# A change to a kernel

A Trainium2 kernel in Tile. Each change is traced through the code before it is run; then its result is given, and at the end why.

## The reference

~~~python
import numpy as np
def setup_inputs():
    batch, n_heads, seq_t, seq_s, channels = 8, 12, 512, 512, 64
    return {
        "x": np.random.randn(batch, n_heads, seq_t, channels).astype(np.float32),
        "y": np.random.randn(batch, n_heads, seq_s, channels).astype(np.float32),
    }
def reference(x: np.ndarray, y: np.ndarray) -> np.ndarray:
    return np.einsum('bhtc,bhsc->bhts', x, y).astype(np.float32)
import numpy as _np_drawn
_drawn = setup_inputs
def setup_inputs():
    _np_drawn.random.seed(105514959)
    return _drawn()
~~~

## The kernel

This version passes the check below.

~~~python
from contextlib import ExitStack
import concourse.bass as bass
import concourse.tile as tile
from concourse import bass_utils, mybir
from concourse._compat import with_exitstack
@with_exitstack
def kernel_body(
    ctx: ExitStack,
    tc: tile.TileContext,
    x: bass.AP,
    y: bass.AP,
    out: bass.AP,
):
    nc = tc.nc
    B, H, T, C = x.shape
    _, _, S, _ = y.shape
    P = 128
    G = 16
    Q = P // G
    R = T // Q
    NG = B * H // G
    NH = 2 * NG
    V = G // 4
    K = 8
    E = R // K
    D = 32
    SLOTS = 5
    TURNS = NH // 2
    SPLIT = V * NH - 2 * V + 1
    GROUP = 4
    MANY = 2
    BANKS = MANY * K + 2
    BEHIND = {SPLIT: range(3), SPLIT + 4: range(3, 5)}
    APART = ((32, 4, 0), (33, 4, 8), (52, 11, 16), (53, 11, 38))
    REST = 60
    FIFTH = 16
    fp32 = mybir.dt.float32
    bf16 = mybir.dt.bfloat16
    u32 = mybir.dt.uint32
    COPY = mybir.ActivationFunctionType.Copy
    assert C == 2 * D and S == T and R == 2 * D and Q * V == D
    xv = x.rearrange("b h t c -> (b h t c)").rearrange("(g p n) -> g p n", p=P, n=R * C)
    yv = y.rearrange("b h t c -> (b h t c)").rearrange("(g p n) -> g p n", p=P, n=R * C)
    ov = out.rearrange("b h t s -> (b h t s)").rearrange(
        "(o u h q n) -> o h q u n", u=2, h=V, q=Q * E, n=K * S
    )
    wide = out.rearrange("b h t s -> (b h t s)").rearrange(
        "(o u g q n) -> o g q u n", u=2, g=V // 2, q=Q * E, n=2 * K * S
    )
    LONG = range(2 * V, V * NH - 2)
    LATE = (5, 6, 1, 2, 3, 4, 5, 6, 0, 1, 2, 3, 4, 5, 6, 0, 1, 2, 3, 4)
    sb = ctx.enter_context(tc.tile_pool(name="sb", bufs=1))
    ps = ctx.enter_context(tc.tile_pool(name="ps", bufs=1, space=bass.MemoryType.PSUM))
    slot_row = sb.tile([P, SLOTS * K * S], fp32, name="slots")
    slots = [slot_row[:, i * K * S:(i + 1) * K * S] for i in range(SLOTS)]
    keep = sb.tile([P, (NG - 1) * R * D + (2 * NG - 1) * R // 2 * D], u32, name="keep")
    xks = [
        keep[:, i * R * D:(i + 1) * R * D].bitcast(bf16).rearrange("p (r c) -> p r c", c=C)
        for i in range(NG - 1)
    ]
    y_places = [
        keep[:, (2 * (NG - 1) + i) * R // 2 * D:(2 * (NG - 1) + i + 1) * R // 2 * D]
        for i in range(2 * NG - 1)
    ]
    ybs = [y_places[:NG - 1], y_places[NG - 1:]]
    late_row = keep[:, (2 * NG - 1) * R // 2 * D:(2 * NG - 1) * R // 2 * D + 2 * K * S].bitcast(fp32)
    slots += [late_row[:, i * K * S:(i + 1) * K * S] for i in range(2)]
    under_late = {SLOTS: [("yb", 0, b, ch) for b in range(1, NG - 1) for ch in range(2)],
                  SLOTS + 1: [("yb", 1, b, ch) for b in range(NG - 2) for ch in range(2)]}
    spare = sb.tile([P, 2, 5 * D // 2], fp32, name="spare")
    xbs = [sb.tile([P, K * E * D], u32, name=f"xb{half}") for half in range(2)]
    xTs = [sb.tile([P, K * D * E], u32, name=f"xT{i}") for i in range(2)]
    yTs = [sb.tile([P, D * R // 2], u32, name=f"yT{i}") for i in range(2)]
    pms = [ps.tile([P, 4, S], fp32, name=f"pm{i}") for i in range(2)]
    engines = {"act": nc.scalar, "dve": nc.vector, "pool": nc.gpsimd, "pe": nc.tensor, "sp": nc.sync}
    sems, ticks, known, snaps, writer, readers = {}, {}, {e: {} for e in engines}, {}, {}, {}
    def need(name, points, known_by=None, held=None):
        best = {}
        for p, v in points:
            if known[name].get(p, 0) < v:
                best[p] = max(best.get(p, 0), v)
        for p, v in list(best.items()):
            if any(snaps[q, w].get(p, 0) >= v for q, w in best.items() if q != p):
                del best[p]
        if known_by is not None:
            assert all(p in dict(known_by) and v <= dict(known_by)[p] for p, v in best.items())
        for p, v in best.items():
            if held is not None:
                held.append((p, v))
            elif known_by is None:
                engines[name].wait_ge(sems[p], v)
            known[name][p] = v
            for q, w in snaps[p, v].items():
                known[name][q] = max(known[name].get(q, 0), w)
    lanes = {"act": ("act", "ev0", "ev1"), "dve": ("dve", "tr")}
    def emit(name, make, reads=(), writes=(), dma=None, lane=None, known_by=None, held=None):
        points = [writer[r] for r in (*reads, *writes) if r in writer]
        points += [v for w in writes for v in readers.get(w, ())]
        if name == "pool" and name in ticks:
            points.append((name, ticks[name]))
        need(name, points, known_by, held)
        p, step = (lane or name, V if lane == "tr" else 1) if dma is None else (f"dma{dma}", 16)
        if p not in sems:
            sems[p] = tc.alloc_semaphore(p)
        if held is not None:
            held.append(make)
        elif make is not None:
            make().then_inc(sems[p], step)
        at = (p, ticks.get(p, 0) + step)
        ticks[p] = at[1]
        snaps[at] = {**known[name], p: at[1]}
        if dma is None:
            for q in lanes.get(name, (name,)):
                snaps[at][q] = ticks.get(q, 0)
        for r in reads:
            readers.setdefault(r, []).append(at)
        for w in writes:
            writer[w], readers[w] = at, []
    made_slots, loaded, held = [], {}, {}
    in_front = ["dve", "pool", "dve", "act"]
    def copy(name, dst, src, reads, writes):
        emit(
            name,
            lambda: nc.scalar.activation(dst, src, COPY)
            if name == "act"
            else engines[name].tensor_copy(dst, src),
            reads,
            writes,
        )
    def both(i):
        return [("slot", i, 0), ("slot", i, 1)]
    def place(o):
        if o < V * NH - len(LATE):
            return (2 * NG + o + 1) % SLOTS
        return LATE[o - V * NH]
    def slot():
        n = len(made_slots)
        made_slots.append(place(n - 2 * NG))
        return made_slots[-1]
    def load(n):
        i = loaded[n] = slot()
        emit(
            "sp",
            lambda: nc.sync.dma_start(slots[i], (yv if n % 2 else xv)[n // 2]),
            writes=both(i),
            dma=i,
        )
    def compress(n):
        i = loaded.pop(n)
        g = n // 2
        if n % 2 == 0:
            xk = g % (NG - 1)
            dst = xks[xk].rearrange("p r c -> p (r c)")
            copy("act", dst, slots[i], both(i), [("xk", xk)])
            return
        ys = slots[i].rearrange("p (r c) -> p r c", c=C)
        for half in range(2):
            b = g % (NG - 1 + half)
            yv2 = ybs[half][b].bitcast(bf16).rearrange("p (j c w) -> p j w c", j=R // 2, w=2)
            for ch in range(2):
                copy(
                    in_front[2 * half + ch],
                    yv2[ch * 64:(ch + 1) * 64],
                    ys[half * 64:(half + 1) * 64, :, ch * D:(ch + 1) * D].rearrange(
                        "p (j w) c -> p j w c", w=2
                    ),
                    both(i),
                    [("yb", half, b, ch)],
                )
    def rows_together(i):
        return K if i == SPLIT // V else 2 * K
    def mix(i, name, part):
        g, half = divmod(i, 2)
        ch, u = divmod(part, 2)
        lo = half * 64 + u * D
        xk = g % (NG - 1)
        rows = rows_together(i)
        xv2 = xbs[half].bitcast(bf16).rearrange("p (k e c u) -> p k e c u", k=rows, c=D, u=2)
        copy(
            name,
            xv2[part * D:(part + 1) * D, :, :, :, u],
            xks[xk][lo:lo + D, :, ch * D:(ch + 1) * D].rearrange("p (e k) c -> p k e c", k=rows),
            [("xk", xk)],
            [("xb", half, part)],
        )
    def transposes(i):
        g, half = divmod(i, 2)
        b = g % (NG - 1 + half)
        rows = rows_together(i)
        emit(
            "dve",
            lambda: nc.vector.transpose(
                xTs[half].rearrange("p (k r e) -> p k e r", k=rows, r=D),
                xbs[half].rearrange("p (k e c) -> p k e c", k=rows, c=D),
            ),
            [("xb", half, part) for part in range(4)],
            [("xT", half)],
        )
        emit(
            "dve",
            lambda: nc.vector.transpose(
                yTs[half].rearrange("p (r j) -> p j r", r=D),
                ybs[half][b].rearrange("p (j c) -> p j c", c=D),
            ),
            [("yb", half, b, ch) for ch in range(2)],
            [("yT", half)],
            lane="tr",
        )
    def products(o, k):
        i, half, pm = o // V, o // V % 2, k // 4
        emit("pe", None, [("xT", half), ("yT", half)], [("pm", pm)],
             known_by=[(f"ev{pm}", o + 1), ("tr", (i + 1) * V)])
    def four(j, pm, split):
        half, h = divmod(j, V)
        yT = yTs[half].bitcast(bf16)
        for b in range(4):
            if split:
                xT = xTs[half].bitcast(bf16).rearrange("p (k h m) -> p k h m", k=K, h=V)
                last = nc.tensor.matmul(
                    pms[pm][:, b, :], xT[:, 4 * pm + b, h, :], yT[:, h * S:(h + 1) * S],
                    start=True, stop=True,
                )
                continue
            xT = xTs[half].bitcast(bf16).rearrange("p (k h m) -> p k h m", k=2 * K, h=V)
            for i in range(2):
                at = h // 2 * 2 + i
                last = nc.tensor.matmul(
                    pms[pm][i * 64:(i + 1) * 64, b, :], xT[:, h % 2 * K + 4 * pm + b, at, :],
                    yT[:, at * S:(at + 1) * S],
                    start=True, stop=True,
                )
        return last
    def all_products():
        with nc.tensor.Fori(2 * V, 2 * V * TURNS + 1, 2 * V) as t:
            counts = [nc.tensor.snap(t - i) for i in range(2 * V - 1, 0, -1)] + [t]
            def tile(j, split=False):
                if j % V == 0:
                    nc.tensor.wait_ge(sems["tr"], counts[j + V - 1])
                for pm in range(2):
                    nc.tensor.wait_ge(sems[f"ev{pm}"], counts[j])
                    four(j, pm, split).then_inc(sems["pe"], 1)
            def behind(o):
                for step in held[o]:
                    if callable(step):
                        step().then_inc(sems["pe"], 1)
                    else:
                        nc.tensor.wait_ge(sems[step[0]], step[1])
            with nc.tensor.If(t == 2 * V * TURNS):
                for j in range(V):
                    tile(j, True)
                    if j == SPLIT % V:
                        behind(SPLIT)
            with nc.tensor.If(t < 2 * V * TURNS):
                for j in range(V):
                    tile(j)
            for j in range(V, 2 * V):
                tile(j)
                if j == (SPLIT + V) % (2 * V):
                    with nc.tensor.If(t == 2 * V * TURNS):
                        behind(SPLIT + V)
    kept = keep[:, :BANKS * S].bitcast(fp32)
    runs = kept[:, :MANY * K * S].rearrange("p (j n) -> p j n", j=MANY)
    picked = keep[:, (3 * NG + 1) * R // 2 * D:].bitcast(bf16)[:, :BANKS * 96].rearrange("p (b m) -> p b m", b=BANKS)
    def pick():
        half, h = divmod(SPLIT % (2 * V), V)
        xT = xTs[half].bitcast(bf16).rearrange("p (k h q u) -> p k h q u", k=K, h=V, u=2)[:, :, h, :, 0]
        under = [("yb", 1, NG - 2, ch) for ch in range(2)]
        for at, (p, many, first) in enumerate(APART):
            emit(
                "dve",
                lambda: nc.vector.tensor_copy(
                    picked[:, :MANY * K, p:p + 4 * many - 3:4].rearrange("p (j k) e -> p j k e", j=MANY),
                    xT[:, :, first:first + MANY * many].rearrange("p k (j e) -> p j k e", j=MANY),
                ),
                [("xT", half)],
                [("picked", at)] + (under if at == 0 else []),
            )
        for u, rows in enumerate((slice(REST, None), slice(FIFTH + 1, FIFTH + 4))):
            xT = xTs[half].bitcast(bf16).rearrange("p (k h q u) -> p k h q u", k=K, h=V, u=2)[:, :, h, :, u]
            units = 4 * len(range(*rows.indices(4 * 16)))
            emit(
                "dve",
                lambda: nc.vector.tensor_copy(
                    picked[:, MANY * K:, 32 + u::4][:, :, :units].rearrange("p b (r c) -> p b r c", c=4),
                    xT[:, :, rows].rearrange("p (c b) r -> p b r c", b=2),
                ),
                [("xT", half)],
                [("picked", len(APART) + u)],
            )
    def pieces(o):
        half, h = divmod(SPLIT % (2 * V), V)
        yT = yTs[half].bitcast(bf16)
        held[o] = []
        for g in BEHIND[o]:
            pm = (g - BEHIND[o][0]) % 2
            banks = range(g * GROUP, min(BANKS, (g + 1) * GROUP))
            def make(banks=banks, pm=pm):
                for b, bank in enumerate(banks):
                    last = nc.tensor.matmul(
                        pms[pm][:96, b, :], picked[:, bank, :], yT[:, h * S:(h + 1) * S],
                        start=True, stop=True,
                    )
                return last
            emit(
                "pe", make, [("picked", at) for at in range(len(APART) + 2)] + [("yT", half)],
                [("pm", pm)], held=held[o],
            )
            copy(
                "act" if pm else "dve", kept[:96, banks[0] * S:(banks[-1] + 1) * S],
                pms[pm].rearrange("p j s -> p (j s)")[:96, :len(banks) * S],
                [("pm", pm)], [("xk", g)],
            )
        need("pe", [v for pm in range(2) for v in readers[("pm", pm)]], held=held[o])
    def step(at):
        to = spare[0:17:4, :, at * D // 2:(at + 1) * D // 2]
        emit(
            "pool",
            lambda: nc.gpsimd.dma_start(to, xv[0, 0:5].rearrange("p (a b c) -> p a b c", a=2, c=D)[:, :, 0, :D // 2]),
            dma="side",
        )
    def send():
        dst, dst1 = (ov[SPLIT // V, SPLIT % V][:, u] for u in range(2))
        for p, many, first in APART:
            name = "sp" if many == 4 else "pool"
            if first == APART[-1][2]:
                step(4)
            emit(
                name,
                lambda: engines[name].dma_start(
                    dst[first:first + MANY * many].rearrange("(j e) n -> e j n", j=MANY),
                    runs[p:p + 4 * many - 3:4],
                ),
                reads=[("xk", g) for g in range(NG - 1)],
                dma=made_slots[-1] if name == "sp" else "side",
            )
        for to, src in (
            (dst[REST:], kept[32:93:4, MANY * K * S:]),
            (dst1[FIFTH + 1:FIFTH + 4], kept[33:78:4, MANY * K * S:]),
        ):
            to = to.rearrange("r (c n) -> (r c) n", c=4)
            emit(
                "sp",
                lambda: nc.sync.dma_start(to, src),
                reads=[("xk", g) for g in range(NG - 1)],
                dma=made_slots[-1],
            )
    def store(o, s):
        i, h = divmod(o, V)
        to, src = ov[i, h], slots[s]
        if i != SPLIT // V:
            second = h % 2
            to = wide[i, h // 2][:, :, second * K * S:(second + 1) * K * S]
            one = place(o - second)
            if o in LONG and place(o - second + 1) == one + 1 != SLOTS:
                if second or o < V * NH - 4 * V:
                    need("sp", [writer[at] for at in both(s)])
                if second:
                    row, at = (slot_row, one) if one < SLOTS else (late_row, 0)
                    to, src = wide[i, h // 2], row[:, at * K * S:(at + 2) * K * S]
                    emit("sp", lambda: nc.sync.dma_start(to, src), reads=both(s - 1) + both(s), dma=s)
                return
        if o == SPLIT:
            to = to[:, 1]
            emit("sp", lambda: nc.sync.dma_start(to[::4], src[1::8]), reads=both(s), dma=s)
            for c in range(1, 4):
                emit("sp", lambda: nc.sync.dma_start(to[c:FIFTH:4], src[2 * c + 1:2 * FIFTH:8]), reads=both(s), dma=s)
                emit(
                    "pool",
                    lambda: nc.gpsimd.dma_start(to[FIFTH + 4 + c::4], src[2 * FIFTH + 9 + 2 * c::8]),
                    reads=both(s),
                    dma="side",
                )
                step(c)
            return
        emit("sp", lambda: nc.sync.dma_start(to, src), reads=both(s), dma=s)
    def result(o, s):
        for k in range(0, K, 4):
            pm = k // 4
            products(o, k)
            emit(
                "act",
                lambda: nc.scalar.activation(
                    slots[s][:, k * S:(k + 4) * S], pms[pm].rearrange("p j s -> p (j s)"), COPY
                ),
                [("pm", pm)],
                [("slot", s, pm)] + under_late.pop(s, []) * (pm == 0),
                lane=f"ev{pm}",
            )
        if o < V * NH - 1:
            store(o, s)
    def prepare(i):
        if i < NH:
            transposes(i)
        if i + 1 < NH:
            for part in range(4):
                mix(i + 1, "dve", part)
    with tc.tile_critical(sync_engine=mybir.EngineType.Pool) as work:
        for at in range(2):
            sems[f"ev{at}"] = tc.alloc_semaphore(f"ev{at}")
            ticks[f"ev{at}"] = 1
            nc.scalar.sem_inc(sems[f"ev{at}"], 1)
        for g in range(SLOTS):
            load(g)
        step(0)
        for half, name in enumerate(("dve", "pool")):
            emit(
                name,
                lambda: engines[name].memset(xbs[half], 0.0),
                writes=[("xb", half, part) for part in range(4)],
            )
        front = []
        for n in range(2 * NG):
            if n == 11:
                result(3, slot())
            compress(n)
            mix(n // 4, "pool", n % 4)
            if n == 4:
                transposes(0)
            if n < 5:
                load(n + SLOTS)
            elif n in (6, 8):
                load(n // 2 + 7)
            elif n < 10:
                front.append(slot())
            if n > 7 and n < 11:
                result(n - 8, front[n - 8])
            if n == 9:
                transposes(1)
        prepare(2)
        for o in range(V, V * NH):
            result(o, slot())
            if o in BEHIND:
                pieces(o)
            if o == max(BEHIND):
                send()
            if o % V == V - 1:
                prepare(o // V + 2)
            if o == SPLIT - V - 1:
                pick()
        all_products()
    with tc.tile_critical() as rest:
        need("dve", [(p, ticks[p]) for p in ("dmaside", *(f"dma{i}" for i in range(len(slots))))])
    tc.add_manual_dep(
        rest, work.name,
        mybir.DependencyInfo(mybir.DependencyClass.NoSync, mybir.DependencyReason.DATA),
        reason="the transfers are awaited behind the work",
    )
    last = nc.sync.dma_start(wide[NH - 1, V // 2 - 1][:, :, K * S:], slots[made_slots[-1]])
    tc.add_manual_dep(
        last.ins, rest.name,
        mybir.DependencyInfo(mybir.DependencyClass.NoSync, mybir.DependencyReason.DATA),
        reason="the other transfers are awaited while the last store runs",
    )
_INS = ['x', 'y']
_OUTS = [((8, 12, 512, 512), 'float32')]
def kernel(**inputs):
    import numpy as _np
    import concourse.bacc as _bacc
    import concourse.tile as _tile
    from concourse import mybir as _mybir
    from concourse.bass_utils import run_bass_kernel_spmd as _run
    nc = _bacc.Bacc("TRN2", target_bir_lowering=False, num_devices=1)
    arrays, args = {}, []
    for name in _INS:
        a = _np.ascontiguousarray(inputs[name])
        if a.dtype.kind in "iu":
            a = a.astype(_np.int64)
        arrays[f"in_{name}_dram"] = a
        args.append(nc.dram_tensor(f"in_{name}_dram", a.shape, _mybir.dt.from_np(a.dtype), kind="ExternalInput").ap())
    for i, (shape, dtype) in enumerate(_OUTS):
        dt = _mybir.dt.from_np(_np.dtype(dtype))
        args.append(nc.dram_tensor(f"out_{i}_dram", shape, dt, kind="ExternalOutput").ap())
    with _tile.TileContext(nc) as tc:
        kernel_body(tc, *args)
    r = _run(nc, [arrays], core_ids=[0])
    got = tuple(r.results[0][f"out_{i}_dram"] for i in range(len(_OUTS)))
    return got[0]
~~~

## The check

Each version is built for the chip and then run in the instruction-level simulator with its race detector on. The run must end, and the outputs must be finite and agree with the reference within bounds. A version can fail by a data race, a semaphore race, a deadlock, NaN or inf, wrong values, a read of memory that it has not written, or a refusal by the build. The simulator fills memory that was never written with NaN and refuses most reads of bytes that still belong to an earlier tile. Tile gives a tile its slot at its first write; tiles of one tag take their slots in the order in which the code first writes them, while other ready work may be reordered; a deadlock over slots is found when the kernel is built.

## Change 1, to the kernel above

~~~diff
--- before.py
+++ after.py
@@ -31,9 +31,11 @@
     MANY = 2
     BANKS = MANY * K + 2
     BEHIND = {SPLIT: range(3), SPLIT + 4: range(3, 5)}
-    APART = ((32, 4, 0), (33, 4, 8), (52, 11, 16), (53, 11, 38))
+    APART = [(p + 2 * u, many, first, u) for u in range(2)
+             for p, many, first in ((32, 4, 0), (33, 4, 8), (52, 11, 16), (53, 11, 38))]
     REST = 60
-    FIFTH = 16
+    EARLY = 33
+    UNITS = ((0, 0, 10), (0, 10, 16), (1, 0, 12), (1, 12, 16))
     fp32 = mybir.dt.float32
     bf16 = mybir.dt.bfloat16
     u32 = mybir.dt.uint32
@@ -48,7 +50,7 @@
         "(o u g q n) -> o g q u n", u=2, g=V // 2, q=Q * E, n=2 * K * S
     )
     LONG = range(2 * V, V * NH - 2)
-    LATE = (5, 6, 1, 2, 3, 4, 5, 6, 0, 1, 2, 3, 4, 5, 6, 0, 1, 2, 3, 4)
+    LATE = (5, 6, 1, 2, 3, 4, 5, 6, 0, 1, 2, 3, 4, None, 5, 6, 0, 1, 2, 3)
     sb = ctx.enter_context(tc.tile_pool(name="sb", bufs=1))
     ps = ctx.enter_context(tc.tile_pool(name="ps", bufs=1, space=bass.MemoryType.PSUM))
     slot_row = sb.tile([P, SLOTS * K * S], fp32, name="slots")
@@ -67,7 +69,7 @@
     slots += [late_row[:, i * K * S:(i + 1) * K * S] for i in range(2)]
     under_late = {SLOTS: [("yb", 0, b, ch) for b in range(1, NG - 1) for ch in range(2)],
                   SLOTS + 1: [("yb", 1, b, ch) for b in range(NG - 2) for ch in range(2)]}
-    spare = sb.tile([P, 2, 5 * D // 2], fp32, name="spare")
+    spare = sb.tile([P, 2, 2 * D], fp32, name="spare")
     xbs = [sb.tile([P, K * E * D], u32, name=f"xb{half}") for half in range(2)]
     xTs = [sb.tile([P, K * D * E], u32, name=f"xT{i}") for i in range(2)]
     yTs = [sb.tile([P, D * R // 2], u32, name=f"yT{i}") for i in range(2)]
@@ -117,7 +119,7 @@
         for w in writes:
             writer[w], readers[w] = at, []
     made_slots, loaded, held = [], {}, {}
-    in_front = ["dve", "pool", "dve", "act"]
+    in_front = [["dve", "act" if 0 < g < 4 else "pool", "dve", "act"] for g in range(NG)]
     def copy(name, dst, src, reads, writes):
         emit(
             name,
@@ -134,8 +136,8 @@
             return (2 * NG + o + 1) % SLOTS
         return LATE[o - V * NH]
     def slot():
-        n = len(made_slots)
-        made_slots.append(place(n - 2 * NG))
+        o = len(made_slots) - 2 * NG
+        made_slots.append(place(o + (o >= SPLIT)))
         return made_slots[-1]
     def load(n):
         i = loaded[n] = slot()
@@ -159,7 +161,7 @@
             yv2 = ybs[half][b].bitcast(bf16).rearrange("p (j c w) -> p j w c", j=R // 2, w=2)
             for ch in range(2):
                 copy(
-                    in_front[2 * half + ch],
+                    in_front[g][2 * half + ch],
                     yv2[ch * 64:(ch + 1) * 64],
                     ys[half * 64:(half + 1) * 64, :, ch * D:(ch + 1) * D].rearrange(
                         "p (j w) c -> p j w c", w=2
@@ -247,9 +249,10 @@
                         nc.tensor.wait_ge(sems[step[0]], step[1])
             with nc.tensor.If(t == 2 * V * TURNS):
                 for j in range(V):
-                    tile(j, True)
                     if j == SPLIT % V:
                         behind(SPLIT)
+                    else:
+                        tile(j, True)
             with nc.tensor.If(t < 2 * V * TURNS):
                 for j in range(V):
                     tile(j)
@@ -263,26 +266,24 @@
     picked = keep[:, (3 * NG + 1) * R // 2 * D:].bitcast(bf16)[:, :BANKS * 96].rearrange("p (b m) -> p b m", b=BANKS)
     def pick():
         half, h = divmod(SPLIT % (2 * V), V)
-        xT = xTs[half].bitcast(bf16).rearrange("p (k h q u) -> p k h q u", k=K, h=V, u=2)[:, :, h, :, 0]
+        xT = xTs[half].bitcast(bf16).rearrange("p (k h q u) -> p k h q u", k=K, h=V, u=2)[:, :, h]
         under = [("yb", 1, NG - 2, ch) for ch in range(2)]
-        for at, (p, many, first) in enumerate(APART):
+        for at, (p, many, first, u) in enumerate(APART):
             emit(
                 "dve",
                 lambda: nc.vector.tensor_copy(
                     picked[:, :MANY * K, p:p + 4 * many - 3:4].rearrange("p (j k) e -> p j k e", j=MANY),
-                    xT[:, :, first:first + MANY * many].rearrange("p k (j e) -> p j k e", j=MANY),
+                    xT[:, :, first:first + MANY * many, u].rearrange("p k (j e) -> p j k e", j=MANY),
                 ),
                 [("xT", half)],
                 [("picked", at)] + (under if at == 0 else []),
             )
-        for u, rows in enumerate((slice(REST, None), slice(FIFTH + 1, FIFTH + 4))):
-            xT = xTs[half].bitcast(bf16).rearrange("p (k h q u) -> p k h q u", k=K, h=V, u=2)[:, :, h, :, u]
-            units = 4 * len(range(*rows.indices(4 * 16)))
+        for u in range(2):
             emit(
                 "dve",
                 lambda: nc.vector.tensor_copy(
-                    picked[:, MANY * K:, 32 + u::4][:, :, :units].rearrange("p b (r c) -> p b r c", c=4),
-                    xT[:, :, rows].rearrange("p (c b) r -> p b r c", b=2),
+                    picked[:, MANY * K:, 32 + u::4].rearrange("p b (r c) -> p b r c", c=4),
+                    xT[:, :, REST:, u].rearrange("p (c b) r -> p b r c", b=2),
                 ),
                 [("xT", half)],
                 [("picked", len(APART) + u)],
@@ -319,28 +320,29 @@
             dma="side",
         )
     def send():
-        dst, dst1 = (ov[SPLIT // V, SPLIT % V][:, u] for u in range(2))
-        for p, many, first in APART:
+        dst = [ov[SPLIT // V, SPLIT % V][:, u] for u in range(2)]
+        skips = 1
+        for p, many, first, u in APART:
             name = "sp" if many == 4 else "pool"
-            if first == APART[-1][2]:
-                step(4)
+            if name == "pool" and p > 52:
+                step(skips)
+                skips += 1
             emit(
                 name,
                 lambda: engines[name].dma_start(
-                    dst[first:first + MANY * many].rearrange("(j e) n -> e j n", j=MANY),
+                    dst[u][first:first + MANY * many].rearrange("(j e) n -> e j n", j=MANY),
                     runs[p:p + 4 * many - 3:4],
                 ),
                 reads=[("xk", g) for g in range(NG - 1)],
                 dma=made_slots[-1] if name == "sp" else "side",
             )
-        for to, src in (
-            (dst[REST:], kept[32:93:4, MANY * K * S:]),
-            (dst1[FIFTH + 1:FIFTH + 4], kept[33:78:4, MANY * K * S:]),
-        ):
-            to = to.rearrange("r (c n) -> (r c) n", c=4)
+        for u, lo, hi in UNITS:
             emit(
                 "sp",
-                lambda: nc.sync.dma_start(to, src),
+                lambda: nc.sync.dma_start(
+                    dst[u][REST:].rearrange("r (c n) -> (r c) n", c=4)[lo:hi],
+                    kept[32 + u + 4 * lo:4 * hi + 29 + u:4, MANY * K * S:],
+                ),
                 reads=[("xk", g) for g in range(NG - 1)],
                 dma=made_slots[-1],
             )
@@ -352,26 +354,13 @@
             to = wide[i, h // 2][:, :, second * K * S:(second + 1) * K * S]
             one = place(o - second)
             if o in LONG and place(o - second + 1) == one + 1 != SLOTS:
-                if second or o < V * NH - 4 * V:
+                if second or o < EARLY:
                     need("sp", [writer[at] for at in both(s)])
                 if second:
                     row, at = (slot_row, one) if one < SLOTS else (late_row, 0)
                     to, src = wide[i, h // 2], row[:, at * K * S:(at + 2) * K * S]
                     emit("sp", lambda: nc.sync.dma_start(to, src), reads=both(s - 1) + both(s), dma=s)
                 return
-        if o == SPLIT:
-            to = to[:, 1]
-            emit("sp", lambda: nc.sync.dma_start(to[::4], src[1::8]), reads=both(s), dma=s)
-            for c in range(1, 4):
-                emit("sp", lambda: nc.sync.dma_start(to[c:FIFTH:4], src[2 * c + 1:2 * FIFTH:8]), reads=both(s), dma=s)
-                emit(
-                    "pool",
-                    lambda: nc.gpsimd.dma_start(to[FIFTH + 4 + c::4], src[2 * FIFTH + 9 + 2 * c::8]),
-                    reads=both(s),
-                    dma="side",
-                )
-                step(c)
-            return
         emit("sp", lambda: nc.sync.dma_start(to, src), reads=both(s), dma=s)
     def result(o, s):
         for k in range(0, K, 4):
@@ -428,9 +417,14 @@
                 transposes(1)
         prepare(2)
         for o in range(V, V * NH):
-            result(o, slot())
+            if o != SPLIT:
+                result(o, slot())
             if o in BEHIND:
                 pieces(o)
+            if o == SPLIT:
+                for pm in range(2):
+                    emit("act", None, lane=f"ev{pm}")
+                    nc.scalar.sem_inc(sems[f"ev{pm}"], 1)
             if o == max(BEHIND):
                 send()
             if o % V == V - 1:
~~~

### Trace

1. Hunks, in order.
- `APART` doubles over `u`; `FIFTH` is replaced by `EARLY`, `UNITS`: columns of `picked`, partitions of `kept`.
- `LATE`: `None` at one place, later slots shifted.
- `spare` narrows from 80 to 64 columns.
- `in_front`: one `yb` copy moves from Pool to ACT for g = 1..3.
- `slot()` skips `SPLIT`.
- `compress` indexes `in_front[g]`.
- `all_products`: `behind(SPLIT)` replaces tile j = 1; `pms`, `pe`, `ev0/1`.
- `pick`: both `u`.
- `send`: both `u`, three `step`s, `dma{slot}`, `dmaside`.
- `store`: `EARLY`; the `o == SPLIT` block is removed.
- Main loop: no `result(41)`; a `sem_inc` on `ev0`, `ev1`.

2. Constants: NG = 6, NH = 12, V = 4, R = 64, SPLIT = 41, BANKS = 18, `BEHIND` = {41: 0..2, 45: 3..4}. `LATE` keeps 20 entries and starts at o = 28.

3. Slots. `LATE[o - 48]`: 36→0, 37→1, 38→2, 39→3, 40→4, 41→None, 42→5, 43→6, 44→0, 45→1, 46→2, 47→3. Is `None` ever used? After result 40, `slot()` has o = 41 and calls `place(42)` = 5; the last call gives `place(47)` = 3. `store` calls `place` only under `i != SPLIT // V`, which excludes 40..43. Results 44 and 45 pair in slots 0 and 1, stored on `dma1`; 46 is outside `LONG`; the closing store reads `slots[made_slots[-1]]` = slot 3. Reuse goes through `readers`: 42 waits on the 34/35 store (`dma6`), 44 on 36/37 (`dma1`), 46 on 38/39 (`dma3`). `ticks["dma5"]` exists through `store(42)`, so the closing `need` finds every key.

4. `EARLY` adds one SP wait at o = 32 on the evacuation of slot 3. That evacuation needs only stores issued earlier, so no cycle forms.

5. `spare` is `[P, 2, 64]`. `name == "pool" and p > 52` holds for p = 53, 54, 55: `step(1..3)`, plus `step(0)`. Columns 0..63 in four disjoint pieces of 16, inside the tile.

6. `pick`. `xT` is `p k q u` = 128×8×64×2. Columns of `picked` for banks 0..15: u = 0 gives 32..44, 33..45, 52..92, 53..93; u = 1 gives 34..46, 35..47, 54..94, 55..95, all step 4 and disjoint; the last slice end is 55 + 44 − 3 = 96. Banks 16, 17: `32 + u::4` is 16 columns = r 4 × c 4, and `xT[:, :, REST:, u]` is k 8 × r 4, split as c 4 × b 2. Shapes agree. The matmul reads all 96 columns; are the unpicked ones written? `picked` starts at word 19·1024, which is `ybs[1][4]`, fully written by `compress` with finite bf16, and 1728 ≤ 2048 elements. `under` at `at == 0` makes DVE wait for its writers and reader before the first copy.

7. `send` coverage. Rows for each u: 0–7, 8–15, 16–37, 38–59 from `APART`. `UNITS` sources: 32:69:4 (10), 72:93:4 (6), 33:78:4 (12), 81:94:4 (4), matching `lo:hi`; partition 32 + u + 4(4r + c) holds chunk c of row 60 + r, as `pick` placed it. Highest partition read is 95, inside `kept[:96]`. All 64 rows × 2 that the removed store block and old `send` wrote are covered once.

8. Removed block: its waits on `both(s)` go with a slot that is no longer filled; its `dmaside` increments leave `ticks` with the transfers. `send` runs at o = 45, so SP uses `dma1` for eight transfers behind the pair store. Can a partial count meet a wait? Slots 0 and 1 are not written again, so the only later wait on `dma1` is the total in `rest`. Each transfer reads `("xk", 0..4)` and so waits on the copies in `pieces`.

9. `pe` count. `products(41)` and `tile(1, True)` both vanish, two increments on each side. Order on both sides: tile 40, pieces 0..2, tile 42. The `tr` wait stays at j = 0.

10. `ev` count. It starts at 1 and is o + 2 after result o: 42 after result 40. With t = 48, `counts[j]` = 41 + j, so tile 42 waits for 43. `emit("act", None, lane=...)` raises the tick to 43 and `nc.scalar.sem_inc` supplies it. Result 42 gives 44, which tile 43 waits for.

11. Does 43 guard PSUM? The Trainium skill, "PSUM — Partial Sum Buffer", warns that a sequencer increment is no completion signal, so 43 may arrive while the ACT copy out of `pms[1]` still runs. Tile 42 does not rely on it: `need("pe", [... readers[("pm", pm)]], held=held[o])` ends `behind(41)` with waits on the DVE and ACT copies. The same `need` fills `known["pe"]`, so the `known_by` assertion in `products(42)` has nothing left over. `snaps[("ev0", 43)]` claims the ACT copy done, yet no buffer records that point as writer or reader, so `need` never waits on it.

12. Can the `sem_inc` be the increment that meets a wait for 42? Such waits: SP before `store(40)`, and PE in `held[41]`. Piece 0 writes `pms[0]` and holds `ev0 >= 42`; piece 1 holds `ev1 >= 42`, since `snaps[("ev0", 42)]` knows only `ev1` = 41. The ACT copy of piece 1 is preceded by `engines["act"].wait_ge(sems["pe"], v)` for piece 1, and the `sem_inc` lines follow that wait in ACT's program. PE reaches v only after both waits for 42 passed, when no `sem_inc` has been issued yet. Both evacuation increments therefore precede 43, and 44 follows through PE's wait for 43.

13. Deadlock around 41: DVE runs `pick` (o = 36), `transposes(11)` (o = 39, needing tiles up to 39), then copies 0 and 2; ACT runs evacuation 40, copy 1, the increments; PE needs only those. Every wait points backwards in trace order.

14. `in_front`. For g = 1..3, half 0, ch 1, ACT reads partitions 0..63 of an fp32 slot and writes partitions 64..127 of `ybs[0][g]` as bf16 in SBUF. Partitions come from dim 0, as the Trainium skill, "SBUF — State Buffer", requires; three free dims, as in ACT's half 1 copy. Whether ACT may write at another start partition than it reads, the Trainium skill does not say; its stated start-partition check concerns VectorE inputs. Ordering is carried by `both(i)` and `("yb", 0, b, 1)`: the next write of the slot and `transposes` wait on `act`. These copies (n = 3, 5, 7) come before the first `result` at n = 8 and need only loads.

15. Weighing. Indices, coverage and counts agree, and no fault follows from the printed lines. The riskiest new access is tile 42 writing `pms[1]` after an increment that does not signal completion of the ACT copy, closed by the last `need("pe", ...)` in `pieces`; next the `sem_inc` pair, closed by ACT's wait on `pe`. The residual doubt is a refusal of the shifted ACT copy, then a semaphore race report. The forecast is a pass.

Verdict before the run: it passes the check (chance of passing: 82 in 100).

### Result

The version passed the check.

## Why change 1 passed

A near version failed with a semaphore race:

~~~text
SemaphoreRace: PE (I-639) waits for semaphore $100 ev0 >= 42, which can be met by Activation (I-544) (incremented it to 42) and also by Activation (I-549) (incremented it to 43): on hardware the wait may pass after either.
~~~

From that version to this one:

~~~diff
--- before.py
+++ after.py
@@ -120,5 +120,5 @@
             writer[w], readers[w] = at, []
     made_slots, loaded, held = [], {}, {}
-    in_front = ["dve", "pool", "dve", "act"]
+    in_front = [["dve", "act" if 0 < g < 4 else "pool", "dve", "act"] for g in range(NG)]
     def copy(name, dst, src, reads, writes):
         emit(
@@ -162,5 +162,5 @@
             for ch in range(2):
                 copy(
-                    in_front[2 * half + ch],
+                    in_front[g][2 * half + ch],
                     yv2[ch * 64:(ch + 1) * 64],
                     ys[half * 64:(half + 1) * 64, :, ch * D:(ch + 1) * D].rearrange(
@@ -418,12 +418,12 @@
         prepare(2)
         for o in range(V, V * NH):
+            if o != SPLIT:
+                result(o, slot())
+            if o in BEHIND:
+                pieces(o)
             if o == SPLIT:
                 for pm in range(2):
                     emit("act", None, lane=f"ev{pm}")
                     nc.scalar.sem_inc(sems[f"ev{pm}"], 1)
-            else:
-                result(o, slot())
-            if o in BEHIND:
-                pieces(o)
             if o == max(BEHIND):
                 send()
~~~

The weak place is the pair `nc.scalar.sem_inc(sems[f"ev{pm}"], 1)` that stands in for the evacuations of `result(SPLIT, ...)`. The rule comes from the message: a wait must not be satisfiable by a second increment that is ordered neither after the wait nor after the increments that the wait counts. One of PE's waits ahead of piece 0 in `behind(SPLIT)` is `ev0 >= 42`, which is meant for the evacuation of result 40.

In the near version the `sem_inc` lines stand before `pieces(o)`, directly behind that evacuation on ACT. The message names PE's wait (I-639) and two increments, I-544 to 42 and I-549 to 43, likely the evacuation and the `sem_inc`. The Trainium skill, "PSUM — Partial Sum Buffer", states that a sequencer instruction waits only for earlier instructions to be dispatched, so the count could reach 42 while `pms[0]` is still being read (on a chip: not run).

Here `if o == SPLIT:` follows `pieces(o)`. The ACT copy of piece 1 reads `("pm", 1)`, so `need` emits `engines[name].wait_ge(sems[p], v)` on `pe` ahead of it. PE reaches that value only after passing `ev0 >= 42` and `ev1 >= 42`, and the `sem_inc` lines come later in ACT's program. The count 43 does not signal completion of the ACT copy of piece 1; tile 42 is kept off `pms` by `need("pe", [v for pm in range(2) for v in readers[("pm", pm)]], held=held[o])`.

The trace in hindsight. Step 12 decided it: it found the PE waits for 42 and the ACT wait on `pe` that precedes the `sem_inc` lines, exactly the order the near version lacks. Step 11 closed the other risk. The result settles two doubts of steps 14 and 15: the build accepts the ACT copy that reads partitions 0..63 and writes 64..127, and the simulator reports no semaphore race. Step 14 had left the first open without a rule; its behaviour on a chip is not run.

To carry over. When a removed engine instruction's semaphore increment is replaced by a bare `sem_inc`, list every wait for a count below it and find a wait or an explicit drain on the issuing engine that places the `sem_inc` after those waits or after the increments that they count. Then check that another wait or an explicit drain guards the memory, since the `sem_inc` signals no completion of work that its engine has neither waited for nor drained.
